# Sliding-window attention layer with RMS norm, gating and output projection

A Trainium2 kernel in Tile, and a series of changes to it. Each change is traced through the code, then its result is given.

The kernel projects the input, scaled by the norm gain, to queries, keys and values with matmuls whose fp32 operands are split into high and low `F32R` parts, 1024 tokens at a time, and passes keys and values through DRAM tiles such as `k_sp` and `v_sp`. `unit` handles two query blocks of one head pair: scores in `ps_s`, a softmax with maximum and sink on VectorE, ScalarE and GpSimd, a transpose in `ps_t`, and products with the values in `ps_o`. The gate and output projections then run as seven block products each (`ORDER`), with sums of quarters prepared in `stationary` and `prepare`, and with a second accumulator pool opened once the attention pools are closed. All tiles come from tagged pools with a fixed number of slots. Data dependencies between tile accesses, tracked by the framework, order the engines and the DMAs.

## The inputs

The reference program's inputs, by name, type and shape:

~~~text
x: float32 [1, 2048, 2048]
rel_bias: float32 [32, 32]
swa_norm: float32 [1, 2048]
swa_w_in: float32 [1, 2048, 4608]
swa_q_gain: float32 [1, 64]
swa_k_gain: float32 [1, 64]
swa_sinks: float32 [1, 32]
swa_w_out: float32 [1, 2048, 2048]
rwkv_norm: float32 [0, 2048]
rwkv_mix: float32 [0, 6, 2048]
rwkv_w_in: float32 [0, 4, 2048, 2048]
rwkv_w0: float32 [0, 2048]
rwkv_w_lora1: float32 [0, 2048, 96]
rwkv_w_lora2: float32 [0, 96, 2048]
rwkv_a0: float32 [0, 2048]
rwkv_a_lora1: float32 [0, 2048, 96]
rwkv_a_lora2: float32 [0, 96, 2048]
rwkv_k_k: float32 [0, 2048]
rwkv_k_a: float32 [0, 2048]
rwkv_r_k: float32 [0, 32, 64]
rwkv_gn_w: float32 [0, 2048]
rwkv_gn_b: float32 [0, 2048]
rwkv_w_out: float32 [0, 2048, 2048]
mlstm_norm: float32 [0, 2048]
mlstm_w_in: float32 [0, 2048, 8208]
mlstm_b_i: float32 [0, 8]
mlstm_b_f: float32 [0, 8]
mlstm_h_gain: float32 [0, 8, 256]
mlstm_w_out: float32 [0, 2048, 2048]
fox_norm: float32 [0, 2048]
fox_w_in: float32 [0, 2048, 8224]
fox_b_f: float32 [0, 32]
fox_q_gain: float32 [0, 64]
fox_k_gain: float32 [0, 64]
fox_w_out: float32 [0, 2048, 2048]
~~~

## The kernel

This version passes the check below.

~~~python
import math
from contextlib import ExitStack
import concourse.bass as bass
import concourse.tile as tile
from concourse import bass_utils, mybir
from concourse.masks import make_identity
from concourse._compat import with_exitstack
F32 = mybir.dt.float32
F32R = mybir.dt.float32r
I8 = mybir.dt.int8
AF = mybir.ActivationFunctionType
ALU = mybir.AluOpType
AX = mybir.AxisListType
P = 128
D = 2048
S = 2048
KT = D // P
HALF = 1024
NB = HALF // P
CH = 512
HEADS = 32
DH = 64
EPS = 1e-6
RAW = 4
NEG = -1e30
@with_exitstack
def swa_layer_kernel(ctx: ExitStack, tc: tile.TileContext, xT: bass.AP, x: bass.AP, w_in: bass.AP,
                     w_out: bass.AP, g_norm: bass.AP, q_gain: bass.AP, k_gain: bass.AP,
                     sinks: bass.AP, band: bass.AP, out: bass.AP):
    nc = tc.nc
    PSUM, DRAM = bass.MemoryType.PSUM, bass.MemoryType.DRAM
    const = ctx.enter_context(tc.tile_pool(name="const", bufs=1))
    big = ctx.enter_context(tc.tile_pool(name="big", bufs=2 * KT - 4))
    rest = ctx.enter_context(tc.tile_pool(name="rest", bufs=4))
    st = ctx.enter_context(tc.tile_pool(name="st", bufs=2))
    evp = ctx.enter_context(tc.tile_pool(name="evp", bufs=4))
    attention = ctx.enter_context(ExitStack())
    at = attention.enter_context(tc.tile_pool(name="at", bufs=2))
    dram = ctx.enter_context(tc.tile_pool(name="dram", bufs=1, space=DRAM))
    ps_acc = ctx.enter_context(tc.tile_pool(name="ps_acc", bufs=4, space=PSUM))
    ps_s = attention.enter_context(tc.tile_pool(name="ps_s", bufs=1, space=PSUM))
    ps_t = attention.enter_context(tc.tile_pool(name="ps_t", bufs=1, space=PSUM))
    ps_o = attention.enter_context(tc.tile_pool(name="ps_o", bufs=1, space=PSUM))
    k_sp = [dram.tile([2, P, S], F32, name=f"k_sp{g}") for g in range(4)]
    v_sp = [dram.tile([S, P], F32, name=f"v_sp{g}") for g in range(4)]
    o_sp = [dram.tile([P, S], F32, name=f"o_sp{b}") for b in range(KT)]
    o2_sp = [[dram.tile([P, 4, 8, P], F32, name=f"o2_sp{t}{h}") for h in range(2)] for t in range(4)]
    x1_sp = [dram.tile([P, HALF], F32, name=f"x1_sp{i}") for i in range(8)]
    u3_sp = [dram.tile([P, HALF], F32, name=f"u3_sp{i}") for i in range(8)]
    s2_sp = [dram.tile([P, HALF], F32, name=f"s2_sp{i}") for i in range(8)]
    t2_sp = [dram.tile([P, HALF], F32, name=f"t2_sp{k}") for k in range(8)]
    r_sp = [dram.tile([NB, P], F32, name=f"r_sp{c}") for c in range(2)]
    ident = const.tile([P, P], F32, name="ident")
    make_identity(nc, ident)
    maskU = const.tile([P, P], I8, name="maskU")
    nc.gpsimd.memset(maskU, 1)
    nc.gpsimd.affine_select(out=maskU, in_=maskU, pattern=[[1, P]], compare_op=ALU.is_gt,
                            fill=0.0, base=0, channel_multiplier=-1)
    negt = const.tile([P, 1], F32, name="negt")
    nc.gpsimd.memset(negt, NEG)
    mhalf = const.tile([P, 16], F32, name="mhalf")
    nc.gpsimd.memset(mhalf, -0.5)
    gT = const.tile([P, KT], F32, name="gT")
    ones = const.tile([P, 1], F32, name="ones")
    nc.gpsimd.memset(ones, 1.0)
    msum = const.tile([P, NB, 4], F32, name="msum")
    eps_t = const.tile([P, S // P], F32, name="eps_t")
    rstd = const.tile([P, S // P], F32, name="rstd")
    zero = nc.gpsimd.to_reg(0.0)
    def load_big(c, ks=range(KT), cuts=(0, HALF), xsq=None):
        hi, lo = [], []
        for k in ks:
            raw = st.tile([P, HALF], F32, tag="raw", name="raw", bufs=RAW)
            h, l = [big.tile([P, HALF], F32R, tag="big", name=n) if k < KT - 2 else
                    rest.tile([P, HALF], F32R, tag="rest", name=n) for n in ("bigh", "bigl")]
            for a, b in zip(cuts, cuts[1:]):
                nc.sync.dma_start(out=raw[:, a:b], in_=xT[k * P:(k + 1) * P, c * HALF + a:c * HALF + b])
                nc.scalar.activation(out=h[:, a:b], in_=raw[:, a:b], func=AF.Copy, scale=gT[:, k:k + 1])
                nc.vector.scalar_tensor_tensor(out=l[:, a:b], in0=raw[:, a:b], scalar=gT[:, k:k + 1],
                                               in1=h[:, a:b].bitcast(F32), op0=ALU.mult, op1=ALU.subtract)
                if xsq:
                    square_sums(k, raw, a, b, xsq)
            hi.append(h)
            lo.append(l)
        return hi, lo
    def load_stat(src, qs=range(2), cuts=(0, HALF), between=None, eng=nc.vector):
        parts = []
        for q in qs:
            raw = st.tile([P, HALF], F32, tag="raw", name="raw", bufs=RAW)
            for a, b in zip(cuts, cuts[1:]):
                nc.sync.dma_start(out=raw[:, a:b].rearrange("p (k c) -> p k c", c=P),
                                  in_=src[:, q * 8 + a // P:q * 8 + b // P, :])
                if between and a == 0:
                    between()
            parts += split_stat(raw, cuts, eng)
        return parts
    def split_stat(raw, cuts=(0, HALF), eng=nc.vector):
        parts = []
        for n in range(2):
            h = st.tile([P, CH], F32R, tag="wh", name="wh", bufs=3)
            l = st.tile([P, CH], F32R, tag="wl", name="wl", bufs=3)
            for a, b in zip(cuts, cuts[1:]):
                a, b = max(a - n * CH, 0), min(b - n * CH, CH)
                if a < b:
                    r = raw[:, n * CH + a:n * CH + b]
                    nc.scalar.copy(out=h[:, a:b], in_=r)
                    eng.tensor_tensor(out=l[:, a:b], in0=r, in1=h[:, a:b].bitcast(F32), op=ALU.subtract)
            parts.append((h, l))
        return parts
    def new_acc():
        return [ps_acc.tile([P, CH], F32, tag="acc", name="acc") for _ in range(2)]
    def gemm(stat, res, acc=None, ks=range(KT), last=KT - 1):
        if acc is None:
            acc = new_acc()
        for k in ks:
            h, l = stat[k // 4]
            cs = slice((k % 4) * P, (k % 4 + 1) * P)
            for n in range(2):
                nc.tensor.matmul(acc[n], h[:, cs], res[0][k][:, n * CH:(n + 1) * CH],
                                 start=(k == 0), stop=False)
            for n in range(2):
                nc.tensor.matmul(acc[n], h[:, cs], res[1][k][:, n * CH:(n + 1) * CH],
                                 start=False, stop=False)
            for n in range(2):
                nc.tensor.matmul(acc[n], l[:, cs], res[0][k][:, n * CH:(n + 1) * CH],
                                 start=False, stop=(k == last))
        return acc
    def square_sums(k, raw, a, b, xsq):
        for i in range(a, b, CH):
            cs = slice(i, i + CH)
            if k == 0:
                nc.scalar.activation(out=xsq[i // CH], in_=raw[:, cs], func=AF.Square)
            else:
                sq = evp.tile([P, CH], F32, tag="ev", name="xq")
                nc.scalar.activation(out=sq, in_=raw[:, cs], func=AF.Square)
                nc.vector.tensor_tensor(out=xsq[i // CH], in0=xsq[i // CH], in1=sq, op=ALU.add)
    def block_sums(b):
        for i in range(4):
            xs = evp.tile([P, CH], F32, tag="ev", name="xb")
            nc.sync.dma_start(out=xs, in_=x[b * P:(b + 1) * P, i * CH:(i + 1) * CH])
            nc.scalar.activation(out=xs, in_=xs, func=AF.Square, accum_out=msum[:, b % NB, i:i + 1])
    def stats(c, xsq=None):
        bs = slice(c * NB, (c + 1) * NB)
        ms = at.tile([P, NB], F32, tag="ms", name="ms")
        if xsq:
            ss = ps_t.tile([P, NB], F32, tag="t", name="xss")
            for b in range(NB):
                nc.tensor.matmul(ss[:, b:b + 1], xsq[b // 4][:, b % 4 * P:(b % 4 + 1) * P], ones, start=True, stop=True)
        else:
            ss = at.tile([P, NB], F32, tag="xss", name="xss", bufs=1)
            nc.vector.tensor_reduce(out=ss, in_=msum, op=ALU.add, axis=AX.X)
        nc.vector.tensor_scalar(out=ms, in0=ss, scalar1=1.0 / D, scalar2=EPS, op0=ALU.mult, op1=ALU.add)
        nc.vector.tensor_scalar(out=eps_t[:, bs], in0=ms, scalar1=EPS, scalar2=None, op0=ALU.mult)
        nc.gpsimd.tensor_tensor(out=rstd[:, bs], in0=ms, in1=mhalf[:, 0:NB], op=ALU.pow)
        tp = ps_o.tile([P, CH], F32, tag="o", name="tp")
        nc.tensor.transpose(out=tp[0:NB, 0:P], in_=rstd[:, bs], identity=ident)
        rr = at.tile([P, CH], F32, tag="lg", name="rr")
        nc.vector.tensor_copy(out=rr[0:NB, 0:P], in_=tp[0:NB, 0:P])
        nc.sync.dma_start(out=r_sp[c][:, :], in_=rr[0:NB, 0:P])
    def load_rb(c):
        rb = const.tile([P, HALF], F32, tag="rb", name=f"rb{c}")
        nc.sync.dma_start(out=rb, in_=r_sp[c].rearrange("b p -> (b p)").partition_broadcast(P))
        return rb
    def evac_q(acc, c):
        part = at.tile([P, 32], F32, tag="part", name="part", bufs=1)
        par2 = at.tile([P, 32], F32, tag="par2", name="par2", bufs=1)
        qs = []
        for n in range(2):
            a = acc[n]
            qq = at.tile([P, 2, CH], F32R, tag="qq", name="qq", bufs=4)
            for h in range(2):
                hs, ls = slice(h * DH, (h + 1) * DH), slice((1 - h) * DH, (2 - h) * DH)
                nc.scalar.copy(out=qq[hs, h], in_=a[hs])
                nc.vector.tensor_tensor(out=qq[ls, h], in0=a[hs], in1=qq[hs, h].bitcast(F32), op=ALU.subtract)
            qs.append(qq)
            sq = evp.tile([P, CH], F32, tag="ev", name="sq")
            nc.scalar.activation(out=sq, in_=a, func=AF.Square)
            sqt = evp.tile([P, CH], F32, tag="ev", name="sqt")
            nc.vector.transpose(out=sqt, in_=sq)
            nc.vector.tensor_reduce(out=part[:, n * 16:(n + 1) * 16], in_=sqt.rearrange("p (j f) -> p j f", f=32),
                                    op=ALU.add, axis=AX.X)
        aq = at.tile([P, 2, NB], F32, tag="aq", name="aq", bufs=1)
        for h in range(2):
            r = slice(h * DH, h * DH + 32)
            nc.vector.tensor_copy(out=par2[r], in_=part[h * DH + 32:(h + 1) * DH])
            for j in range(4):
                nc.vector.tensor_tensor(out=aq[j * 32:(j + 1) * 32, h], in0=part[r].rearrange("p (b j) -> p b j", j=4)[:, :, j],
                                        in1=par2[r].rearrange("p (b j) -> p b j", j=4)[:, :, j], op=ALU.add)
        nc.vector.scalar_tensor_tensor(
            out=aq, in0=aq, scalar=1.0 / DH, in1=eps_t[:, c * NB:(c + 1) * NB].unsqueeze(1).broadcast_to([P, 2, NB]),
            op0=ALU.mult, op1=ALU.add)
        rq = at.tile([P, 2, NB], F32, tag="rq", name="rq", bufs=4)
        nc.gpsimd.tensor_tensor(out=rq.rearrange("p h b -> p (h b)"), in0=aq.rearrange("p h b -> p (h b)"),
                                in1=mhalf, op=ALU.pow)
        return qs, rq
    def transposed(acc, tiles):
        late = any(acc is a for a in accs)
        ts = []
        for n in range(2):
            pool, tag = ((ps_t, "t"), (ps_o, "o"))[n]
            ts.append(pool.tile([P, CH], F32, tag=tag, name="tr") if late else acc[n])
        for t, src in zip(ts, tiles):
            for j in range(4):
                nc.tensor.transpose(out=t[:, j * P:(j + 1) * P], in_=src[:, j * P:(j + 1) * P], identity=ident)
        return ts
    def copy_out(acc):
        cs = [evp.tile([P, CH], F32, tag="ev", name="kv") for _ in range(2)]
        for n in range(2):
            nc.scalar.copy(out=cs[n], in_=acc[n])
        return cs
    def evac_k(acc, c, pair, kcs):
        ts = transposed(acc, kcs)
        ak = at.tile([P, NB, 2], F32, tag="ak", name="ak", bufs=1)
        for n, t in enumerate(ts):
            sq = evp.tile([P, CH], F32, tag="ev", name="ksq")
            nc.scalar.activation(out=sq, in_=t, func=AF.Square)
            nc.vector.tensor_reduce(out=ak[:, n * 4:(n + 1) * 4].rearrange("p b g -> p (b g)"),
                                    in_=sq.rearrange("p (a d) -> p a d", d=DH), op=ALU.add, axis=AX.X)
        nc.vector.scalar_tensor_tensor(
            out=ak, in0=ak, scalar=1.0 / DH, in1=eps_t[:, c * NB:(c + 1) * NB].unsqueeze(2).broadcast_to([P, NB, 2]),
            op0=ALU.mult, op1=ALU.add)
        rk = at.tile([P, 2 * NB], F32, tag="rk", name="rk", bufs=1)
        nc.gpsimd.tensor_tensor(out=rk, in0=ak.rearrange("p b g -> p (b g)"), in1=mhalf, op=ALU.pow)
        kns = [evp.tile([P, CH], F32, tag="ev", name="kn") for _ in ts]
        for n, (t, kn) in enumerate(zip(ts, kns)):
            nc.vector.tensor_tensor(out=kn.rearrange("p (a d) -> p a d", d=DH), in0=t.rearrange("p (a d) -> p a d", d=DH),
                                    in1=rk[:, n * 8:(n + 1) * 8].unsqueeze(2).broadcast_to([P, 8, DH]), op=ALU.mult)
        ts = transposed(acc, kns)
        for n, t in enumerate(ts):
            kh = evp.tile([P, CH], F32R, tag="ev", name="kh")
            nc.scalar.activation(out=kh, in_=t, func=AF.Copy, scale=gk)
            kl = evp.tile([P, CH], F32R, tag="ev", name="kl")
            nc.vector.scalar_tensor_tensor(out=kl, in0=t, scalar=gk, in1=kh.bitcast(F32), op0=ALU.mult, op1=ALU.subtract)
            cs = slice(c * HALF + n * CH, c * HALF + (n + 1) * CH)
            for g in range(2):
                gs = slice(g * DH, (g + 1) * DH)
                for i, src in enumerate((kh, kl)):
                    for r in range(2):
                        nc.sync.dma_start(out=k_sp[2 * pair + g][i, r * DH:(r + 1) * DH, cs], in_=src[gs].bitcast(F32))
    def evac_v(acc, c, pair, vcs):
        for n, t in enumerate(transposed(acc, vcs)):
            for m in range(2):
                vt = evp.tile([P, 2, 2, 2, DH], F32R, tag="ev", name="vhl")
                for j in range(2):
                    b = c * NB + n * 4 + m * 2 + j
                    tj = t[:, (m * 2 + j) * P:(m * 2 + j + 1) * P].rearrange("p (g d) -> p g d", d=DH)
                    nc.scalar.activation(out=vt[:, j, :, 0, :], in_=tj, func=AF.Copy, scale=rstd[:, b:b + 1])
                    nc.vector.scalar_tensor_tensor(out=vt[:, j, :, 1, :], in0=tj, scalar=rstd[:, b:b + 1],
                                                   in1=vt[:, j, :, 0, :].bitcast(F32), op0=ALU.mult, op1=ALU.subtract)
                t0 = c * HALF + n * CH + m * 2 * P
                for g in range(2):
                    nc.sync.dma_start(
                        out=v_sp[2 * pair + g][t0:t0 + 2 * P, :].rearrange("(j p) e -> p j e", p=P),
                        in_=vt[:, :, g].bitcast(F32).rearrange("p j s d -> p j (s d)"))
    def load_bias(cb):
        bt = at.tile([P, 2, P], F32, tag="bias", name="bias")
        nc.sync.dma_start(out=bt, in_=band[cb])
        return bt
    def load_kv(g, c, n):
        kk = at.tile([P, 2, 5 * P], F32R, tag="kk", name="kk")
        vv = at.tile([P, 5, P], F32R, tag="vv", name="vv")
        j = c * NB + n * 4
        lo = 0 if j else 1
        ts = slice((j - 1 + lo) * P, (j + 4) * P)
        nc.sync.dma_start(out=kk[:, :, lo * P:].bitcast(F32), in_=k_sp[g][:, :, ts].rearrange("i p t -> p i t"))
        nc.sync.dma_start(out=vv[:, lo:].bitcast(F32), in_=v_sp[g][ts, :].rearrange("(b p) e -> p b e", p=P))
        return kk, vv
    def unit(cb, j, qq, rq, kk, vv, bt):
        i0 = j % 4
        hs = slice(2 * cb, 2 * cb + 2)
        first = j == 0
        s = ps_s.tile([P, 2, 2, 2 * P], F32, tag="s", name="s")
        for b in range(2):
            lo = P if first and b == 0 else 0
            for h in range(2):
                for i in range(2):
                    nc.tensor.matmul(s[:, b, h, lo:], qq[:, h, (i0 + b) * P:(i0 + b + 1) * P],
                                     kk[:, i, (i0 + b) * P + lo:(i0 + b + 2) * P], start=(i == 0), stop=(i == 1))
        if first:
            mask = maskU.unsqueeze(1).broadcast_to([P, 2, P])
            nc.vector.copy_predicated(out=s[:, 0, :, P:], mask=mask, data=negt.unsqueeze(2).broadcast_to([P, 2, P]))
            nc.vector.copy_predicated(out=s[:, 1, :, P:], mask=mask, data=s[:, 1, :, 0:P])
        else:
            sf = s.rearrange("p b h k -> p (b h) k")
            nc.vector.copy_predicated(out=sf[:, :, P:], mask=maskU.unsqueeze(1).broadcast_to([P, 4, P]), data=sf[:, :, 0:P])
        lg = at.tile([P, 2, 2, P], F32, tag="lg", name="lg")
        for b in range(2):
            for h in range(2):
                r = rq[:, h, j % NB + b:j % NB + b + 1]
                nc.vector.scalar_tensor_tensor(out=lg[:, b, h], in0=s[:, b, h, P:], scalar=r, in1=bt[:, h, :],
                                               op0=ALU.mult, op1=ALU.add)
        lf = lg.rearrange("p b h k -> p (b h) k")
        mx = at.tile([P, 2, 2], F32, tag="mx", name="mx")
        nc.vector.tensor_reduce(out=mx.rearrange("p b h -> p (b h)"), in_=lf, op=ALU.max, axis=AX.X)
        nm = at.tile([P, 2, 2], F32, tag="nm", name="nm")
        nc.vector.scalar_tensor_tensor(out=nm, in0=mx, scalar=-1.0, in1=nsink[:, hs].unsqueeze(1).broadcast_to([P, 2, 2]),
                                       op0=ALU.mult, op1=ALU.min)
        es = at.tile([P, 2, 2], F32, tag="es", name="es")
        nc.vector.tensor_tensor(out=es, in0=nm, in1=sink[:, hs].unsqueeze(1).broadcast_to([P, 2, 2]), op=ALU.add)
        den = at.tile([P, 2, 2], F32, tag="den", name="den")
        for b in range(2):
            for h in range(2):
                nc.scalar.activation(out=lg[:, b, h], in_=lg[:, b, h], func=AF.Exp, bias=nm[:, b, h:h + 1],
                                     accum_out=den[:, b, h:h + 1])
        nc.scalar.activation(out=es, in_=es, func=AF.Exp)
        nc.vector.tensor_tensor(out=den, in0=den, in1=es, op=ALU.add)
        nc.vector.reciprocal(out=den, in_=den)
        nc.gpsimd.tensor_tensor(out=lf, in0=lf, in1=den.rearrange("p b h -> p (b h)").unsqueeze(2).broadcast_to([P, 4, P]),
                                op=ALU.mult)
        t = ps_t.tile([P, 4, P], F32, tag="t", name="pt")
        for i in range(4):
            nc.tensor.transpose(out=t[:, i, :], in_=lf[:, i, :], identity=ident)
        ph = at.tile([P, 4, P], F32R, tag="ph", name="ph", bufs=1)
        nc.scalar.copy(out=ph, in_=t)
        pl = at.tile([P, 4, P], F32R, tag="pl", name="pl", bufs=1)
        nc.vector.tensor_tensor(out=pl, in0=t, in1=ph.bitcast(F32), op=ALU.subtract)
        cur, prev = [], []
        for n, src in (("php", ph), ("plp", pl)):
            dst = at.tile([P, 4, P], F32R, tag=n, name=n, bufs=1)
            nc.gpsimd.affine_select(out=dst, in_=src.bitcast(F32), pattern=[[0, 4], [-1, P]], compare_op=ALU.is_gt,
                                    fill=zero, base=0, channel_multiplier=1)
            nc.gpsimd.affine_select(out=src, in_=src.bitcast(F32), pattern=[[0, 4], [1, P]], compare_op=ALU.is_ge,
                                    fill=zero, base=0, channel_multiplier=-1)
            prev.append(dst)
            cur.append(src)
        o = ps_o.tile([P, 4, P], F32, tag="o", name="o")
        for b in range(2):
            terms = [] if first and b == 0 else [(vv[:, i0 + b, :], p) for p in prev]
            terms += [(vv[:, i0 + b + 1, :], p) for p in cur]
            for i, (v, p) in enumerate(terms):
                nc.tensor.matmul(o[:, 2 * b:2 * b + 2, :], v, p[:, 2 * b:2 * b + 2, :],
                                 start=(i == 0), stop=(i == len(terms) - 1))
        bot = at.tile([DH, 4, P], F32, tag="bot", name="bot", bufs=1)
        nc.scalar.copy(out=bot, in_=o[DH:P])
        og = at.tile([P, 2, P], F32, tag="og", name="og", bufs=1)
        for h in range(2):
            nc.vector.tensor_tensor(out=og[h * DH:(h + 1) * DH], in0=o[0:DH, h::2, :], in1=bot[:, h::2, :], op=ALU.add)
        nc.sync.dma_start(out=o_sp[cb][:, j * P:(j + 2) * P], in_=og.rearrange("p b q -> p (b q)"))
    steps = []
    for c in range(2):
        for pair in range(2):
            steps += [("k", c, pair), ("v", c, pair)]
            for i in range(8):
                steps.append(("q", c, pair * 8 + i))
    def stat_src(step):
        kind, c, i = step
        return w_in[{"q": 0, "k": 16, "v": 18}[kind] + i]
    units = {}
    for n, (kind, c, i) in enumerate(steps):
        if kind == "q":
            for b in range(0, NB, 2):
                units.setdefault(n + 1 + b // 4, []).append((i, c * NB + b))
    def evacuate(step, acc, copies=None):
        kind, c, i = step
        if kind == "q":
            queries[i, c] = evac_q(acc, c)
        elif kind == "k":
            with tc.high_priority(offset=400):
                evac_k(acc, c, i, copies or copy_out(acc))
        else:
            evac_v(acc, c, i, copies or copy_out(acc))
    queries, bias, kv = {}, {}, {}
    def beside(n):
        for cb, j in units.get(n, []):
            c, half = j // NB, j % NB // 4
            if (cb, c) not in bias:
                bias[cb, c] = load_bias(cb)
            if (cb // 4, c, half) not in kv:
                kv[cb // 4, c, half] = load_kv(cb // 4, c, half)
            qs, rq = queries[cb, c]
            unit(cb, j, qs[half], rq, *kv[cb // 4, c, half], bias[cb, c])
    accs = [new_acc() for _ in range(2)]
    acc2 = ps_s.tile([P, 2, CH], F32, tag="s", name="acc2")
    acc2 = [acc2[:, n] for n in range(2)]
    sts, res = ([], [], []), ([], [])
    xsq = [at.tile([P, CH], F32, tag="bias", name="xsq") for _ in range(2)]
    def load_x(k):
        if k == 0:
            nc.sync.dma_start(out=gT, in_=g_norm)
        h, l = load_big(0, [k], (0, HALF) if k else (0, CH, HALF), xsq)
        res[0].extend(h)
        res[1].extend(l)
    def load_weights(j, q):
        src = stat_src(steps[j])
        if j == 0:
            sts[0].extend(load_stat(src, [q]) if q else load_stat(src, [q], (0, P, HALF), lambda: load_x(0)))
            return
        raw = st.tile([P, HALF], F32, tag="raw", name="raw", bufs=RAW)
        nc.sync.dma_start(out=raw.rearrange("p (k c) -> p k c", c=P), in_=src[:, q * 8:(q + 1) * 8, :])
        for n in range(2):
            both = at.tile([P, 2, CH], F32R, tag="kk", name="first", bufs=2) if j == 1 else \
                at.tile([P, 2, CH], F32R, tag="qq", name="first", bufs=4)
            r = raw[:, n * CH:(n + 1) * CH]
            nc.scalar.copy(out=both[:, 0], in_=r)
            nc.vector.tensor_tensor(out=both[:, 1], in0=r, in1=both[:, 0].bitcast(F32), op=ALU.subtract)
            sts[j].append((both[:, 0], both[:, 1]))
    load_weights(0, 0)
    load_weights(1, 0)
    for k in range(KT):
        if k:
            load_x(k)
        if k == 1:
            load_weights(2, 0)
        if 5 <= k < 8:
            load_weights(k - 5, 1)
        gemm(sts[0], res, accs[0], [k])
        gemm(sts[1], res, accs[1], [k])
        for j in (0, 1) if k == 1 else (k,) if k else ():
            gemm(sts[2], res, acc2, [j])
    stat = load_stat(stat_src(steps[3]))
    gk = const.tile([P, 1], F32, name="gk")
    gk2 = const.tile([P, 1], F32, name="gk2")
    for h in range(2):
        nc.sync.dma_start(out=gk[h * DH:(h + 1) * DH], in_=q_gain)
        nc.sync.dma_start(out=gk2[h * DH:(h + 1) * DH], in_=k_gain)
    nc.vector.scalar_tensor_tensor(out=gk, in0=gk, scalar=DH ** -0.5, in1=gk2, op0=ALU.mult, op1=ALU.mult)
    sink = const.tile([P, HEADS], F32, name="sink")
    nc.sync.dma_start(out=sink, in_=sinks.partition_broadcast(P))
    nsink = const.tile([P, HEADS], F32, name="nsink")
    nc.vector.tensor_scalar(out=nsink, in0=sink, scalar1=-1.0, scalar2=None, op0=ALU.mult)
    stats(0, xsq)
    copies = [copy_out(a) for a in accs]
    evacuate(steps[0], accs[0], copies[0])
    evacuate(steps[1], accs[1], copies[1])
    evacuate(steps[2], acc2)
    for n, step in enumerate(steps):
        if n < 3:
            continue
        nxt = load_stat(stat_src(steps[n + 1]), eng=nc.gpsimd) if n + 1 < len(steps) else None
        if 4 <= n < 4 + NB:
            block_sums(NB + n - 4)
        elif n == 4 + NB:
            stats(1)
        beside(n)
        acc = gemm(stat, res)
        if n + 1 < len(steps) and steps[n + 1][1] != step[1]:
            with tc.high_priority(offset=300):
                res = load_big(1)
        evacuate(step, acc)
        stat = nxt
    M8 = 8
    gp = None
    def vec(out, a, b, op):
        nc.vector.tensor_tensor(out=out, in0=a, in1=b, op=op)
    def pool(out, a, b, op):
        nc.gpsimd.tensor_tensor(out=out, in0=a, in1=b, op=op)
    def bring(raw, src):
        nc.sync.dma_start(out=raw if len(src.shape) == 2 else raw.rearrange("p (k c) -> p k c", c=P), in_=src)
        return raw
    def load_a(src):
        return bring(st.tile([P, HALF], F32, tag="raw", name="araw", bufs=RAW), src)
    def load_b(src):
        return bring(gp.tile([P, HALF], F32, tag="braw", name="braw", bufs=3), src)
    def load_c(src):
        return bring(gp.tile([P, CH], F32, tag="c", name="craw", bufs=4), src)
    def quarter_a(kind, mh, kh, i):
        if kind == "g":
            return w_in[20 + mh * 8 + i][:, kh * 8:(kh + 1) * 8, :]
        t = (1 - mh) * 8 + i
        return o2_sp[t // 4][kh][:, t % 4]
    def quarter_b(kind, kh, nh, k):
        rows = slice((kh * 8 + k) * P, (kh * 8 + k + 1) * P)
        if kind == "g":
            return xT[rows, (1 - nh) * HALF:(2 - nh) * HALF]
        return w_out[rows, nh * HALF:(nh + 1) * HALF]
    def gain(kh, k):
        return gT[:, kh * 8 + k:kh * 8 + k + 1]
    def add_operand(ops, src, scale=None):
        h = big.tile([P, HALF], F32R, tag="big", name="obh")
        l = big.tile([P, HALF], F32R, tag="big", name="obl")
        if scale is not None:
            nc.scalar.activation(out=h, in_=src, func=AF.Copy, scale=scale)
            nc.vector.scalar_tensor_tensor(out=l, in0=src, scalar=scale, in1=h.bitcast(F32), op0=ALU.mult, op1=ALU.subtract)
        else:
            nc.scalar.copy(out=h, in_=src)
            vec(l, src, h.bitcast(F32), ALU.subtract)
        ops[0].append(h)
        ops[1].append(l)
    def minus(kind, k, a, b):
        if kind == "g":
            nc.scalar.activation(out=b, in_=b, func=AF.Copy, scale=gain(0, k))
            nc.vector.scalar_tensor_tensor(out=a, in0=a, scalar=gain(1, k), in1=b, op0=ALU.mult, op1=ALU.subtract)
        else:
            vec(a, a, b, ALU.subtract)
    def sum_t2(kind, k):
        b12, b11, b22 = [load_b(quarter_b(kind, kh, nh, k)) for kh, nh in ((0, 1), (0, 0), (1, 1))]
        vec(b12, b12, b11, ALU.subtract)
        minus(kind, k, b22, b12)
        nc.sync.dma_start(out=t2_sp[k], in_=b22)
        return b22
    def prepare(kind, name, ops, k):
        scale = None
        if name in ("b11", "b21", "b22"):
            kh, nh = int(name[1]) - 1, int(name[2]) - 1
            raw, scale = load_b(quarter_b(kind, kh, nh, k)), gain(kh, k)
        elif name == "t2":
            raw = load_b(t2_sp[k]) if k < 4 else sum_t2(kind, k)
        elif name == "t3":
            raw, b = load_b(quarter_b(kind, 1, 1, k)), load_b(quarter_b(kind, 0, 1, k))
            minus(kind, k, raw, b)
        elif name == "t4":
            raw, b = load_b(t2_sp[k]), load_b(quarter_b(kind, 1, 0, k))
            if kind == "g":
                nc.vector.scalar_tensor_tensor(out=raw, in0=b, scalar=ngT[:, k:k + 1], in1=raw, op0=ALU.mult, op1=ALU.add)
            else:
                vec(raw, raw, b, ALU.subtract)
        else:
            raw, b, scale = load_b(quarter_b(kind, 0, 1, k)), load_b(quarter_b(kind, 0, 0, k)), gain(0, k)
            vec(raw, raw, b, ALU.subtract)
        add_operand(ops, raw, scale if kind == "g" else None)
    def split_a(raw):
        parts = []
        for n in range(2):
            if n:
                both = rest.tile([P, 2, CH], F32R, tag="rest", name="parts")
                h, l = both[:, 0], both[:, 1]
            else:
                h = st.tile([P, CH], F32R, tag="wh", name="wh", bufs=3)
                l = st.tile([P, CH], F32R, tag="wl", name="wl", bufs=3)
            r = raw[:, n * CH:(n + 1) * CH]
            nc.scalar.copy(out=h, in_=r)
            vec(l, r, h.bitcast(F32), ALU.subtract)
            parts.append((h, l))
        return parts
    def product(parts, ops, accs):
        acc = [accs.tile([P, CH], F32, tag="acc", name="acc") for _ in range(2)]
        return gemm(parts, ops, acc, ks=range(8), last=7)
    def stationary(kind, name, i):
        if name in ("b11", "b21", "t4"):
            return load_a(quarter_a(kind, *{"b11": (0, 0), "b21": (0, 1), "t4": (1, 1)}[name], i))
        if name == "t2":
            a21, a22 = load_a(quarter_a(kind, 1, 0, i)), load_a(quarter_a(kind, 1, 1, i))
            for n in range(2):
                cs = slice(n * CH, (n + 1) * CH)
                a11 = load_c(quarter_a(kind, 0, 0, i)[:, n * 4:(n + 1) * 4])
                pool(a21[:, cs], a21[:, cs], a11, ALU.subtract)
            vec(a22, a22, a21, ALU.add)
            nc.sync.dma_start(out=s2_sp[i], in_=a22)
            return a22
        a = load_a(quarter_a(kind, *{"t3": (0, 0), "t1": (1, 0), "b22": (0, 1)}[name], i))
        b = load_a(s2_sp[i] if name == "b22" else quarter_a(kind, 1, int(name == "t1"), i))
        pool(a, a, b, ALU.add if name == "t1" else ALU.subtract)
        return a
    class Gates:
        kind = "g"
        def begin(self, i, mh, nh):
            return [load_c(o_sp[mh * 8 + i][:, (1 - nh) * HALF + n * CH:(1 - nh) * HALF + (n + 1) * CH]) for n in range(2)]
        def end(self, at, o, n, acc, base, minus=False):
            i, mh, nh = at
            vec(acc, *((base, acc, ALU.subtract) if minus else (acc, base, ALU.add)))
            nc.vector.scalar_tensor_tensor(out=acc, in0=acc, scalar=0.5, in1=rbs[nh][:, n * CH:(n + 1) * CH],
                                           op0=ALU.mult, op1=ALU.mult)
            th = evp.tile([P, CH], F32, tag="ev", name="th") if (mh, nh) == (0, 0) else base
            nc.scalar.activation(out=th, in_=acc, func=AF.Tanh)
            nc.vector.scalar_tensor_tensor(out=th, in0=th, scalar=1.0, in1=acc, op0=ALU.add, op1=ALU.mult)
            pool(o, o, th, ALU.mult)
            nc.sync.dma_start(out=o2_sp[(1 - nh) * 2 + n][mh][:, :, i, :], in_=o.rearrange("p (b q) -> p b q", q=P))
    class Out:
        kind = "o"
        def part(self, ap, at, n):
            i, mh, nh = at
            t = (1 - mh) * 8 + i
            return ap[t * P:(t + 1) * P, nh * HALF + n * CH:nh * HALF + (n + 1) * CH]
        def begin(self, *at):
            return [load_c(self.part(x, at, n)) for n in range(2)]
        def end(self, at, xs, n, acc, base, minus=False):
            pool(xs, xs, base, ALU.add)
            vec(xs, *((xs, acc, ALU.subtract) if minus else (acc, xs, ALU.add)))
            nc.sync.dma_start(out=self.part(out, at, n), in_=xs)
    ORDER = ("b11", "b21", "t2", "t3", "t4", "t1", "b22")
    PUT = {"b21": (0, 0), "t4": (1, 0), "t1": (1, 1), "b22": (0, 1)}
    rbs = {}
    ngT = const.tile([P, 8], F32, name="ngT")
    nc.vector.tensor_scalar(out=ngT, in0=gT[:, 8:], scalar1=-1.0, scalar2=None, op0=ALU.mult)
    operand = (res[0][:8], res[1][:8])
    stages = {"g": Gates(), "o": Out()}
    flat = [(kind, name) for kind in stages for name in ORDER]
    u = {}
    tiles = [(p, i) for p in range(len(flat)) for i in range(M8)]
    raws, parts = [], []
    for m, (p, i) in enumerate(tiles):
        kind, name = flat[p]
        stage = stages[kind]
        if i == 0:
            nxt = (res[0][8:], res[1][8:]) if p == 0 else ([], [])
            if kind == "g" and name in ("b21", "t1"):
                rbs[int(name == "t1")] = load_rb(int(name == "b21"))
        if p == 0 and i in (0, 2):
            beside(len(steps) + i // 2)
        if p == 0 and i == 4:
            attention.close()
            gp = ctx.enter_context(tc.tile_pool(name="gp", bufs=1, reuse_waits="tile"))
            ps_acc2 = ctx.enter_context(tc.tile_pool(name="ps_acc2", bufs=4, space=PSUM, reuse_waits="tile"))
        while len(raws) < min(len(tiles), m + 4):
            raws.append(stationary(*flat[tiles[len(raws)][0]], tiles[len(raws)][1]))
            if len(parts) < min(len(raws) - 1, m + 3):
                parts.append((split_stat if tiles[len(parts)][0] < 2 else split_a)(raws[len(parts)]))
        while len(parts) < min(len(tiles), m + 3):
            parts.append((split_stat if tiles[len(parts)][0] < 2 else split_a)(raws[len(parts)]))
        if name == "b21" and i not in u:
            u[i] = gp.tile([P, HALF], F32, tag="u", name="u", bufs=M8)
            nc.sync.dma_start(out=u[i], in_=x1_sp[i])
        base = [u[i][:, n * CH:(n + 1) * CH] for n in range(2)] if i in u else None
        if name in ("t4", "t1"):
            u3 = [bring(evp.tile([P, CH], F32, tag="ev", name="u3"), u3_sp[i][:, n * CH:(n + 1) * CH]) for n in range(2)]
        if name in PUT:
            put = stage.begin(i, *PUT[name])
        if name == "b11":
            if i >= 4:
                sum_t2(kind, i - 4)
        if 0 < p < len(flat) - 1:
            prepare(*flat[p + 1], nxt, i)
        acc = product(parts[m], operand, ps_acc2 if gp is not None and i % 2 else ps_acc)
        if name == "b11" and gp is not None:
            u[i] = gp.tile([P, HALF], F32, tag="u", name="u", bufs=M8)
            base = [u[i][:, n * CH:(n + 1) * CH] for n in range(2)]
        for n in range(2):
            if name == "b11":
                if base:
                    nc.scalar.copy(out=base[n], in_=acc[n])
                else:
                    x1 = evp.tile([P, CH], F32, tag="ev", name="x1")
                    nc.scalar.copy(out=x1, in_=acc[n])
                    nc.sync.dma_start(out=x1_sp[i][:, n * CH:(n + 1) * CH], in_=x1)
            elif name == "t3":
                w = evp.tile([P, CH], F32, tag="ev", name="w")
                vec(w, acc[n], base[n], ALU.add)
                nc.sync.dma_start(out=u3_sp[i][:, n * CH:(n + 1) * CH], in_=w)
            else:
                if name in ("t2", "t1"):
                    vec(base[n], acc[n], base[n], ALU.add)
                if name in PUT:
                    stage.end((i, *PUT[name]), put[n], n, acc[n], u3[n] if name in ("t4", "t1") else base[n], name == "t4")
        if i == M8 - 1:
            operand = nxt
def kernel(**inputs):
    import numpy as np
    import concourse.bacc as bacc
    from concourse.bass_utils import run_bass_kernel_spmd as run
    x = np.ascontiguousarray(np.asarray(inputs["x"])[0])
    dist = (np.arange(P)[:, None] - np.arange(P)[None, :]) % P
    far = 16 + (np.log(np.maximum(dist, 1).astype(np.float32) / 16) / math.log(8) * 16).astype(np.int32)
    bucket = np.where(dist < 16, dist, np.minimum(far, 31))
    arrays = {
        "xT": np.ascontiguousarray(x.T),
        "x": x,
        "w_in": np.ascontiguousarray(np.asarray(inputs["swa_w_in"])[0].reshape(KT, P, 36, P).transpose(2, 1, 0, 3)),
        "w_out": np.ascontiguousarray(np.asarray(inputs["swa_w_out"])[0]),
        "g_norm": np.ascontiguousarray(np.asarray(inputs["swa_norm"])[0].reshape(KT, P).T),
        "q_gain": np.ascontiguousarray(np.asarray(inputs["swa_q_gain"])[0].reshape(DH, 1)),
        "k_gain": np.ascontiguousarray(np.asarray(inputs["swa_k_gain"])[0].reshape(DH, 1)),
        "sinks": np.ascontiguousarray(np.asarray(inputs["swa_sinks"])[0]),
        "band": np.ascontiguousarray(np.asarray(inputs["rel_bias"])[bucket].reshape(P, P, 16, 2).transpose(2, 0, 3, 1)),
    }
    nc = bacc.Bacc("TRN2", target_bir_lowering=False, num_devices=1, dynamic_dma_scratch_size=1024)
    args = [nc.dram_tensor(n, a.shape, mybir.dt.from_np(a.dtype), kind="ExternalInput").ap() for n, a in arrays.items()]
    out = nc.dram_tensor("out", (S, D), F32, kind="ExternalOutput").ap()
    with tile.TileContext(nc, schedule_with_timeline_sim=True) as tc:
        swa_layer_kernel(tc, *args, out)
    r = run(nc, [arrays], core_ids=[0])
    return r.results[0]["out"].reshape(1, S, D)
~~~

## The check

Each version is built for the chip and then run in the instruction-level simulator with its race detector on. The run must end, and the outputs must be finite and agree with the reference within bounds. A version can fail by a data race (a PSUM bank conflict among them), a semaphore race, a deadlock, NaN or inf, wrong values, a read of memory that it has not written, or a refusal by the build. The simulator fills memory that was never written with NaN and refuses most reads of bytes that still belong to an earlier tile. Tile gives a tile its slot at its first write; tiles of one tag take their slots in the order in which the code first writes them, while other ready work may be reordered; a deadlock over slots is found when the kernel is built.

## Change 1, to the kernel above

~~~diff
--- before.py
+++ after.py
@@ -325,8 +325,11 @@
             cur.append(src)
         o = ps_o.tile([P, 4, P], F32, tag="o", name="o")
         for b in range(2):
-            terms = [] if first and b == 0 else [(vv[:, i0 + b, :], p) for p in prev]
-            terms += [(vv[:, i0 + b + 1, :], p) for p in cur]
+            terms = []
+            for part in range(2):
+                if not (first and b == 0):
+                    terms.append((vv[:, i0 + b, :], prev[part]))
+                terms.append((vv[:, i0 + b + 1, :], cur[part]))
             for i, (v, p) in enumerate(terms):
                 nc.tensor.matmul(o[:, 2 * b:2 * b + 2, :], v, p[:, 2 * b:2 * b + 2, :],
                                  start=(i == 0), stop=(i == len(terms) - 1))
~~~

The change builds `terms` in `unit` so that the `prev` and `cur` products alternate, high parts first and low parts second, instead of both `prev` terms preceding both `cur` terms. Two things are to be checked: whether each entry still pairs its block of `vv` with the matching `prev` or `cur` tile, and whether `start` and `stop` still fall on the first and last matmul of each group in `o`.

One loop over `(("php", ph), ("plp", pl))` fills both lists, so `prev` is `php`, `plp` and `cur` is `ph`, `pl`. `load_kv` puts block `j - 1` in slot 0 of `vv`, so the query block at `i0 + b` has its own values in slot `i0 + b + 1` and the preceding block's in slot `i0 + b`. The new lines append slot `i0 + b` only with `prev[part]` and slot `i0 + b + 1` only with `cur[part]`. The four products are unchanged; their order is `php`, `ph`, `plp`, `pl`.

The matmul loop enumerates the finished list: `start` falls on index 0 and `stop` on index 3, or on 0 and 1 where `first and b == 0` leaves two terms. `o` holds 4 x 128 fp32, which is 2 KiB, one bank for both groups. The Trainium skill ("PSUM — Partial Sum Buffer") states that a group's first matmul clears the bank's written bits and leaves the data. Both groups write one bank of one tile, so the framework keeps their matmuls in code order: group `b == 0`, on columns 0 to 255, is complete before group `b == 1` opens on columns 256 to 511, so its sums survive.

Verdict: it passes the check.

Result: the version passed the check.

## Change 2, to the kernel above

~~~diff
--- before.py
+++ after.py
@@ -133,7 +133,7 @@
             else:
                 sq = evp.tile([P, CH], F32, tag="ev", name="xq")
                 nc.scalar.activation(out=sq, in_=raw[:, cs], func=AF.Square)
-                nc.vector.tensor_tensor(out=xsq[i // CH], in0=xsq[i // CH], in1=sq, op=ALU.add)
+                nc.gpsimd.tensor_tensor(out=xsq[i // CH], in0=xsq[i // CH], in1=sq, op=ALU.add)
     def block_sums(b):
         for i in range(4):
             xs = evp.tile([P, CH], F32, tag="ev", name="xb")
~~~

The change moves the running addition of squares into `xsq`, inside `square_sums`, from `nc.vector` to `nc.gpsimd`. Two things are to be checked: whether every operand of that addition lies in memory GpSimd can access, and whether the additions into `xsq` stay ordered among themselves, after the `sq` writes and before the matmuls in `stats`, with the `ev` slots released in time.

`xsq` is allocated from `at` and `sq` from `evp`, and neither pool names a `space`, so both tiles are in SBUF, `[P, CH]` in `F32` from partition 0. The Trainium skill ("GPSIMD Engine Reference") gives GpSimd no PSUM access; the only PSUM tile near this chain is `ss`, which the matmuls in `stats` write. The same page gives each core a fixed 16 partitions, so of GpSimd's own results an in-place addition reads only those that the same core wrote. Every operand is reachable.

At `k == 0` ScalarE writes the two `xsq` tiles; `k` from 1 to 15 gives 30 squares, 15 additions for each tile. An addition reads `sq`, so it waits for the square, and it reads and writes its `xsq` tile, so it follows the previous addition. `stats(0, xsq)` reads both tiles later in the code, so its matmuls wait for the last additions. Tag `ev` has 4 slots; the fifth square needs the first `sq` released, and that `sq` has one reader, an addition that needs only its own square and the earlier writes to its `xsq` tile. The slots turn over without a circle.

Verdict: it passes the check.

Result: the version passed the check.

## Change 3, to the kernel above

~~~diff
--- before.py
+++ after.py
@@ -529,17 +529,14 @@
         if name in ("b11", "b21", "t4"):
             return load_a(quarter_a(kind, *{"b11": (0, 0), "b21": (0, 1), "t4": (1, 1)}[name], i))
         if name == "t2":
-            a21, a22 = load_a(quarter_a(kind, 1, 0, i)), load_a(quarter_a(kind, 1, 1, i))
-            for n in range(2):
-                cs = slice(n * CH, (n + 1) * CH)
-                a11 = load_c(quarter_a(kind, 0, 0, i)[:, n * 4:(n + 1) * 4])
-                pool(a21[:, cs], a21[:, cs], a11, ALU.subtract)
-            vec(a22, a22, a21, ALU.add)
+            a11, a21, a22 = [load_a(quarter_a(kind, mh, kh, i)) for mh, kh in ((0, 0), (1, 0), (1, 1))]
+            pool(a11, a21, a11, ALU.subtract)
+            vec(a22, a22, a11, ALU.add)
             nc.sync.dma_start(out=s2_sp[i], in_=a22)
             return a22
         a = load_a(quarter_a(kind, *{"t3": (0, 0), "t1": (1, 0), "b22": (0, 1)}[name], i))
         b = load_a(s2_sp[i] if name == "b22" else quarter_a(kind, 1, int(name == "t1"), i))
-        pool(a, a, b, ALU.add if name == "t1" else ALU.subtract)
+        vec(a, a, b, ALU.add if name == "t1" else ALU.subtract)
         return a
     class Gates:
         kind = "g"
~~~

In `stationary`, the change loads the whole `a11` quarter through `load_a`, writes the `t2` difference into `a11`, and moves the final two-operand combination from `pool` to `vec`. Two things are to be checked: whether the `RAW` slots of tag `raw` suffice for three `t2` loads beside the tiles still awaiting a split, and whether `a22` still receives `a22 + a21 - a11` before it reaches `s2_sp`.

From `m = 1` on, a trip calls `stationary` for tile `m + 3` and then splits tile `m + 2`, by the bounds `m + 4` and `m + 3`. So when `stationary` runs, only `raws[m + 2]` still awaits its split: one slot, plus three for `a11`, `a21` and `a22`, makes 4, which is `RAW`. Tile `m + 1` was split on the trip before, and the previous tile's `a11` and `a21` have their last readers in its own `vec` and `pool` calls. Splits wait for `wh`, `wl` and `rest` slots that products of earlier tiles free, and no such product needs a `raw` tile of `m + 3`. No circle forms.

The pairs `(0, 0)`, `(1, 0)`, `(1, 1)` name `a11`, `a21`, `a22`, each loaded over all 1024 columns. `pool(a11, a21, a11, ALU.subtract)` leaves `a21 - a11` in `a11`, index by index, and `vec(a22, a22, a11, ALU.add)` adds it. The store to `s2_sp[i]` reads `a22` after that write. The last combination keeps its operands and operation, both in SBUF, where VectorE reaches them.

Verdict: it passes the check.

Result: the version passed the check.

## Change 4, to the kernel above

~~~diff
--- before.py
+++ after.py
@@ -38,9 +38,9 @@
     at = attention.enter_context(tc.tile_pool(name="at", bufs=2))
     dram = ctx.enter_context(tc.tile_pool(name="dram", bufs=1, space=DRAM))
     ps_acc = ctx.enter_context(tc.tile_pool(name="ps_acc", bufs=4, space=PSUM))
-    ps_s = attention.enter_context(tc.tile_pool(name="ps_s", bufs=1, space=PSUM))
-    ps_t = attention.enter_context(tc.tile_pool(name="ps_t", bufs=1, space=PSUM))
-    ps_o = attention.enter_context(tc.tile_pool(name="ps_o", bufs=1, space=PSUM))
+    ps_s = ctx.enter_context(tc.tile_pool(name="ps_s", bufs=1, space=PSUM))
+    ps_t = ctx.enter_context(tc.tile_pool(name="ps_t", bufs=1, space=PSUM))
+    ps_o = ctx.enter_context(tc.tile_pool(name="ps_o", bufs=1, space=PSUM))
     k_sp = [dram.tile([2, P, S], F32, name=f"k_sp{g}") for g in range(4)]
     v_sp = [dram.tile([S, P], F32, name=f"v_sp{g}") for g in range(4)]
     o_sp = [dram.tile([P, S], F32, name=f"o_sp{b}") for b in range(KT)]
@@ -71,8 +71,8 @@
         hi, lo = [], []
         for k in ks:
             raw = st.tile([P, HALF], F32, tag="raw", name="raw", bufs=RAW)
-            h, l = [big.tile([P, HALF], F32R, tag="big", name=n) if k < KT - 2 else
-                    rest.tile([P, HALF], F32R, tag="rest", name=n) for n in ("bigh", "bigl")]
+            h = big.tile([P, HALF], F32R, tag="big", name="bigh")
+            l = big.tile([P, HALF], F32R, tag="big", name="bigl")
             for a, b in zip(cuts, cuts[1:]):
                 nc.sync.dma_start(out=raw[:, a:b], in_=xT[k * P:(k + 1) * P, c * HALF + a:c * HALF + b])
                 nc.scalar.activation(out=h[:, a:b], in_=raw[:, a:b], func=AF.Copy, scale=gT[:, k:k + 1])
~~~

The change enters `ps_s`, `ps_t` and `ps_o` on `ctx` instead of `attention`, and makes `load_big` take all its tiles from `big` rather than the last four from `rest`. Two things are to be checked: whether PSUM has room for `ps_acc2` beside every pool still open after `attention.close()`, and whether the slots of `big` cover all `bigh` and `bigl` tiles live at once.

`ps_acc` has 4 buffers of `[P, CH]` fp32, 2 KiB each: four banks. `ps_s` holds `[P, 2, 2, 2 * P]` fp32, 4 KiB: two banks. `ps_t` and `ps_o` hold one bank each. The sum is 8, and the Trainium skill ("PSUM — Partial Sum Buffer") gives 8 banks per partition. With the three pools entered on `ctx`, `attention.close()` at `p == 0 and i == 4` closes only `at`, so all 8 banks stay reserved. `ps_acc2` then asks for `bufs=4` tiles of 2 KiB, four more banks, and PSUM has none to give.

`big` has `2 * KT - 4` = 28 slots, while `load_big` now takes 32 tiles that `gemm(stat, res)` reads up to `n = 19`. The 29th, `bigh` of `k = 14`, waits for a slot freed by step 19; step 19 waits for `ps_acc` tiles held by `accs`; `accs` wait for `k = 14`. This second fault is a deadlock over slots, found when scheduling runs on leaving the `TileContext`. The pools are laid out inside `swa_layer_kernel`, earlier, so the build stops at `ps_acc2`.

Verdict: the build refuses it.

Result: the version was refused by the build.

~~~text
ValueError: Not enough space for pool "ps_acc2" with 8 kb per partition, max_allocated=0 in MemoryType.PSUM. There was 0 banks left
  Pool allocated at kernel.py:593
  line 659, in kernel: swa_layer_kernel(tc, *args, out)
~~~

## Change 5, on top of change 3

~~~diff
--- before.py
+++ after.py
@@ -325,8 +325,11 @@
             cur.append(src)
         o = ps_o.tile([P, 4, P], F32, tag="o", name="o")
         for b in range(2):
-            terms = [] if first and b == 0 else [(vv[:, i0 + b, :], p) for p in prev]
-            terms += [(vv[:, i0 + b + 1, :], p) for p in cur]
+            terms = []
+            for part in range(2):
+                if not (first and b == 0):
+                    terms.append((vv[:, i0 + b, :], prev[part]))
+                terms.append((vv[:, i0 + b + 1, :], cur[part]))
             for i, (v, p) in enumerate(terms):
                 nc.tensor.matmul(o[:, 2 * b:2 * b + 2, :], v, p[:, 2 * b:2 * b + 2, :],
                                  start=(i == 0), stop=(i == len(terms) - 1))
~~~

The change reorders the `terms` list in `unit`, so that each pass over `part` appends a `prev` product, where one exists, and then a `cur` product. Two things are to be checked: whether the block with `first` set and `b == 0` still omits `prev` and opens its group with `start`, and whether each `vv` index still matches the `prev` or `cur` tile beside it.

`first` is `j == 0`, where `load_kv` computes `lo = 1` and leaves slot 0 of `vv` unwritten. For `b == 0` the guard `if not (first and b == 0)` fails on both passes over `part`, so the list is `(vv[:, 1, :], cur[0])`, `(vv[:, 1, :], cur[1])`. The index test `i == 0` puts `start` on the `ph` product and `len(terms) - 1` puts `stop` on the `pl` product. Slot 0 of this `vv` tile is never read. For `b == 1` four terms follow, opened by `prev[0]`; that start clears written bits in the shared bank and leaves the finished columns 0 to 255 as they are.

`load_kv` fills slot `s` of `vv` with block `s - 1` counted from the half's first block. Block `i0 + b` is therefore in slot `i0 + b + 1`, and its predecessor in slot `i0 + b`. By index within a block, `cur` keeps keys not after the query (`ALU.is_ge`) and `prev` keeps keys after it (`ALU.is_gt`), and each is appended with its own slot. The version it starts from sums the same products, in another order.

Verdict: it passes the check.

Result: the version passed the check.
